# A change to a kernel

A Trainium2 kernel in Tile. Each change is traced through the code before it is run; then its result is given, and at the end why.

## The inputs

From the reference program:

~~~python
D_MODEL = 1024
BATCH = 1
SEQ = 256
DEPTH = 2
GRID_W = 64
CTX_LEN = 256
ATTN_HEAD_DIM = 64
ATTN_HEADS = 8
ATTN_KV_HEADS = 2
ATTN_Q_PER_KV = ATTN_HEADS // ATTN_KV_HEADS
ATTN_WIDTH = ATTN_HEADS * ATTN_HEAD_DIM
ATTN_KV_WIDTH = ATTN_KV_HEADS * ATTN_HEAD_DIM
Q_BLOCK = 128
ROPE_THETA = 10000.0
ROPE_AXIS_DIM = ATTN_HEAD_DIM // 2
GLA_HEADS = 4
GLA_DK = 64
GLA_DV = 128
GLA_K_WIDTH = GLA_HEADS * GLA_DK
GLA_V_WIDTH = GLA_HEADS * GLA_DV
GLA_GATE_RANK = 16
GLA_GATE_TEMP = 16.0
GLA_CHUNK = 64
SGU_GROUPS = 4
SGU_CHUNK = 128
SGU_WIDTH = 512
SGU_GROUP_DIM = SGU_WIDTH // SGU_GROUPS
DEEPNORM_ALPHA = (2 * DEPTH) ** 0.25
DEEPNORM_BETA = (8 * DEPTH) ** -0.25
EPS = 1e-6
SPLIT_SIZES = (
    ATTN_WIDTH, ATTN_KV_WIDTH, ATTN_KV_WIDTH, ATTN_WIDTH,
    GLA_K_WIDTH, GLA_K_WIDTH, GLA_V_WIDTH, GLA_GATE_RANK, GLA_GATE_RANK,
    GLA_V_WIDTH,
    SGU_WIDTH, SGU_WIDTH, SGU_WIDTH,
    D_MODEL, D_MODEL, D_MODEL,
)
PROJ_WIDTH = sum(SPLIT_SIZES)
DN_HEADS = 4
def setup_inputs(seed=0):
    out = dict(first_inputs(seed))
    for name, value in second_inputs(seed + 1).items():
        if name != "x":
            out[name + "_2"] = value
    return out
def setup_inputs(seed=0):
    import zlib
    import numpy as np
    out = dict(_drawn_inputs(seed))
    spreads = {}
    factors = {'ctx': 8.0,
     'c_ctx': 8.0,
     'b_ada': 8.0,
     'attn_q_norm': 8.0,
     'attn_k_norm': 8.0,
     'gla_a2_f': 8.0,
     'gla_ab_f': 8.0,
     'gla_a2_b': 8.0,
     'gla_ab_b': 8.0,
     'gla_o_norm': 64.0,
     'sgu_ln_g': 22.149,
     'sgu_ln_b': 45.73,
     'sgu_b': 42.216,
     'w_br_attn': 7.467,
     'cf_conv_b_2': 5.345,
     'cf_ln_w_2': 3.674,
     'cf_ln_b_2': 8.0,
     'gate_b_2': 8.0,
     'dn_norm_w_2': 3.077}
    for name, (base, spread) in spreads.items():
        noise = np.random.default_rng([zlib.crc32(name.encode()), seed]).standard_normal(out[name].shape)
        drawn = base * np.exp(spread * noise) if base else spread * noise
        out[name] = __import__('jax').numpy.asarray(drawn.astype(out[name].dtype))
    for name, factor in factors.items():
        out[name] = (out[name] * factor).astype(out[name].dtype)
    return out
~~~

## The kernel

This version passes the check below. Parts that the changes do not touch are left out, as marked.

~~~python
import numpy as np
import concourse.bass as bass
import concourse.tile as tile
from concourse import mybir
F32 = mybir.dt.float32
F32R = mybir.dt.float32r
I32 = mybir.dt.int32
U8 = mybir.dt.uint8
AF = mybir.ActivationFunctionType
ALU = mybir.AluOpType
AX = mybir.AxisListType
PSUM = bass.MemoryType.PSUM
P = 128
D = 1024
KT = 8
EPS = 1e-6
ALPHA = float(4.0 ** 0.25)
A_Q, A_K, A_V, A_G = 0, 512, 640, 768
G_Q, G_K, G_V, G_A, G_G = 1280, 1536, 1792, 2304, 2336
S_U, S_V, S_G = 2848, 3360, 3872
M_A, M_G, M_S = 4384, 5408, 6432
Q2, K2, V2, Z_A, AB2, CF_V, CF_G, Z_B, GT2 = 0, 512, 1024, 1536, 2048, 2064, 2576, 3088, 3600
def plan():
# ... lines 24 to 27 left out
    for l in range(2):
        def att():
            for c0 in (A_K, A_Q, A_Q + 256):
                for kk in range(2):
                    keys.append(("mv", "w1", l, c0, kk))
        def sgu():
            for g in range(2):
                for kk in range(2):
                    keys.append(("mv", "w1", l, S_V + 256 * g, kk))
            for c0 in (S_U, S_G):
                for c in range(4):
                    keys.append(("st", "w1", l, c0 + 128 * c))
        def gla(g):
            keys.append(("st", "w1", l, G_K + 128 * g))
            for kk in range(2):
                keys.append(("mv", "w1", l, G_V + 256 * g, kk))
            keys.append(("st", "w1", l, G_Q + 128 * g))
        def gate(c0):
            for c in range(4):
                keys.append(("st", "w1", l, c0 + 128 * c))
        def branch(name, m0):
            for jj in range(4):
                keys.append(("br", name, l, jj))
                keys.append(("st", "w1", l, m0 + 256 * jj))
                keys.append(("st", "w1", l, m0 + 256 * jj + 128))
        att()
        sgu()
        gla(0)
        branch("bs", M_S)
        gate(A_G)
        gla(1)
        branch("ba", M_A)
        gate(G_G)
        branch("bg", M_G)
        for n in ((4, 5) if l == 0 else ()):
            for kp in range(4):
                keys.append(("ada", 0, n, kp))
        for n in (range(6) if l == 0 else ()):
            for kp in range(4):
                keys.append(("ada", 1, n, kp))
        for g in range(4):
            for kk in range(2):
                keys.append(("mv", "wo", l, 256 * g, kk))
    for l in range(2):
        for base in (K2, V2, Q2, CF_V, CF_G, Z_A, Z_B):
            for c in range(4):
                keys.append(("st", "w2", l, base + 128 * c))
        for c in range(16):
            keys.append(("st", "w2", l, GT2 + 128 * c))
        for jj in range(4):
            keys.append(("br", "dn", l, jj))
            keys.append(("br", "cf", l, jj))
        for g in range(4):
            for kk in range(2):
                keys.append(("mv", "wo2", l, 256 * g, kk))
    return keys
PLAN = plan()
INDEX = {k: i for i, k in enumerate(PLAN)}
def piece(key, mats):
    if key[0] == "ada":
        _, l, n, kp = key
        w = mats["ada"][l][kp * 256:(kp + 1) * 256, n * 512:(n + 1) * 512]
        return w.reshape(2, P, 512).transpose(1, 0, 2).reshape(P, 1024)
    if key[0] == "st":
        _, name, l, c0 = key
        return mats[name][l][:, c0:c0 + P].reshape(8, P, P).transpose(1, 0, 2).reshape(P, 1024)
    if key[0] == "mv":
        _, name, l, c0, kk = key
        w = mats[name][l][kk * 512:(kk + 1) * 512, c0:c0 + 256]
        return w.reshape(4, P, 256).transpose(1, 0, 2).reshape(P, 1024)
    _, name, l, jj = key
    w = mats[name][l][:, jj * 256:(jj + 1) * 256]
    return w.reshape(4, P, 2, P).transpose(1, 2, 0, 3).reshape(P, 1024)
COLS = {}
def _cols():
    at = 0
    def put(name, n):
        nonlocal at
        COLS[name] = (at, n)
        at += n
    for l in range(2):
        put(("onorm", l), 1)
        put(("sgug", l), 4)
        put(("sgub", l), 4)
        put(("nw", l), 8)
        put(("qkvw", l), 60)
        put(("dnw", l), 1)
        put(("cfw", l), 124)
        put(("cfb", l), 4)
        put(("cflw", l), 4)
        put(("cflb", l), 4)
        put(("gb", l), 16)
        put(("dt", l), 8)
        put(("al", l), 8)
    put("c", 16)
    return at
NCOL = _cols()
class Builder:
    def __init__(self, nc, tc, io):
        self.nc, self.tc, self.io = nc, tc, io
        self.n = 0
    def nm(self, s):
        self.n += 1
        return f"{s}_{self.n}"
    def t(self, pool, shape, dt=F32, tag=None, bufs=None):
        kw = {"tag": tag}
        if bufs is not None:
            kw["bufs"] = bufs
        return pool.tile(shape, dt, name=self.nm(tag), **kw)
    def big(self, shape, dt=F32):
        return self.bigp.tile(shape, dt, name=self.nm("big"), tag="big")
    def ps(self, shape=(P, 512)):
        return self.psX.tile(list(shape), F32, name=self.nm("px"), tag="px")
    def psg(self, shape=(P, 512)):
        return self.psG.tile(list(shape), F32, name=self.nm("pg"), tag="pg")
    def split(self, h, l, src):
        self.nc.scalar.copy(h, src)
        self.nc.vector.tensor_tensor(l, src, h.bitcast(F32), ALU.subtract)
    def mm(self, out, lhsT, rhs, start, stop):
        self.nc.tensor.matmul(out, lhsT, rhs, start=start, stop=stop)
    def mm3(self, out, lh, ll, rh, rl, start, stop):
        self.mm(out, lh, rh, start, False)
        self.mm(out, lh, rl, False, False)
        self.mm(out, ll, rh, False, stop)
    def tr(self, out, in_):
        k = in_.shape[0]
        self.nc.tensor.transpose(out, in_, self.ident[:k, :k])
    def urgent(self):
        return self.tc.high_priority(offset=3000)
    def weight(self, key, split=True):
        nc = self.nc
        with self.urgent():
            raw = self.t(self.wpool, [P, 1024], tag="raw", bufs=3)
            nc.sync.dma_start(raw, self.io["W"][INDEX[key]])
            h = self.t(self.wpool, [P, 1024], F32R, tag="wh")
            l = self.t(self.wpool, [P, 1024], F32R, tag="wl")
            self.split(h, l, raw)
        return h, l
    def rstd(self, pool, out, x, n):
        nc = self.nc
        sh = self.t(pool, [P, n], I32, tag="nw_s")
        nc.vector.tensor_scalar(sh, x.bitcast(I32), 1, None, ALU.logical_shift_right)
        yi = self.t(pool, [P, n], I32, tag="nw_i")
        nc.vector.tensor_scalar(yi, sh, -1.0, float(0x5f3759df), ALU.mult, ALU.add)
        xh = self.t(pool, [P, n], tag="nw_x")
        nc.vector.tensor_scalar(xh, x, -0.5, None, ALU.mult)
        y = yi.bitcast(F32)
        for it in range(3):
            a = self.t(pool, [P, n], tag="nw_a")
            nc.vector.tensor_tensor(a, y, y, ALU.mult)
            b = self.t(pool, [P, n], tag="nw_b")
            nc.vector.tensor_tensor(b, a, xh, ALU.mult)
            o = out if it == 2 else self.t(pool, [P, n], tag="nw_y")
            nc.vector.scalar_tensor_tensor(o, b, 1.5, y, ALU.add, ALU.mult)
            y = o
    def col(self, name):
        a, n = COLS[name]
        return self.cols[:, a:a + n]
    def gemm_st(self, key, t0, tn, width=P):
        h, l = self.weight(key)
        ps = self.psg()
        out = ps[:, :tn]
        for k in range(KT):
            self.mm3(out, h[:, k * P:(k + 1) * P], l[:, k * P:(k + 1) * P],
                     self.hTh[:, k, t0:t0 + tn], self.hTl[:, k, t0:t0 + tn], k == 0, k == KT - 1)
        return out
    def gemm_mv(self, keys, actT, tiles, evac):
        w = [self.weight(k) for k in keys]
        ah, al = actT
        for i in tiles:
            ps = self.psg()
            out = ps[:, :256]
            for k in range(KT):
                h, l = w[k // 4]
                rh = h[:, (k % 4) * 256:(k % 4 + 1) * 256]
                rl = l[:, (k % 4) * 256:(k % 4 + 1) * 256]
                sh = ah[:, k, i * P:(i + 1) * P]
                sl = al[:, k, i * P:(i + 1) * P]
                self.mm(out, sh, rh, k == 0, False)
                self.mm(out, sl, rh, False, False)
                self.mm(out, sh, rl, False, k == KT - 1)
            with self.urgent():
                evac(i, out)
    def build(self):
        nc, tc, io = self.nc, self.tc, self.io
        with tc.tile_pool(name="const", bufs=1) as cp, \
                tc.tile_pool(name="w", bufs=4) as wpool, \
                tc.tile_pool(name="small", bufs=4) as small, \
                tc.tile_pool(name="psG", bufs=2, space=PSUM) as psG, \
                tc.tile_pool(name="psX", bufs=6, space=PSUM) as psX:
            self.cp, self.wpool, self.small, self.psG, self.psX = cp, wpool, small, psG, psX
            con = cp.tile([P, 6 * P], F32, name="con")
            nc.scalar.dma_start(con, io["con"])
            self.ident, self.U1, self.L1, self.Us, self.Ls, self.ones = (con[:, i * P:(i + 1) * P] for i in range(6))
            self.mask = cp.tile([P, 7, P], U8, name="mask")
            self.cols = cp.tile([P, NCOL], F32, name="cols")
            nc.scalar.dma_start(self.cols, io["cols"])
            self.rope = cp.tile([P, 2, 2, 64], F32, name="rope")
            nc.scalar.dma_start(self.rope, io["rope"])
            self.eps = cp.tile([P, 1], F32, name="eps")
            nc.vector.memset(self.eps, EPS)
            self.one = cp.tile([P, 1], F32, name="one")
            nc.vector.memset(self.one, 1.0)
            self.inv512 = cp.tile([P, P], F32, name="inv512")
            nc.vector.memset(self.inv512, 1.0 / 512.0)
            self.sel = cp.tile([P, 4], F32, name="sel")
            nc.vector.memset(self.sel, 0.0)
            nc.vector.memset(self.sel[:, 0:1], 1.0)
            nc.vector.memset(self.sel[:, 3:4], 1.0)
            cc = self.col("c")
            sg = cp.tile([P, 16], F32, name="csg")
            nc.scalar.activation(sg, cc, AF.Sigmoid)
            self.sc = cp.tile([P, 8, 2], F32, name="sc")
            nc.vector.tensor_tensor(self.sc.rearrange("p a b -> p (a b)"), cc, sg, ALU.mult)
            with tc.tile_pool(name="act", bufs=1) as self.act, tc.tile_pool(name="big", bufs=7) as self.bigp:
                self.first_block()
            with tc.tile_pool(name="act2", bufs=1, reuse_waits="tile") as self.act:
                self.second_block()
            self.xp.release()
    def first_block(self):
        self.hTh = self.t(self.act, [P, KT, 512], F32R, tag="hTh")
        self.hTl = self.t(self.act, [P, KT, 512], F32R, tag="hTl")
        with self.tc.tile_pool(name="start", bufs=1) as sp:
            self.start(sp)
        self.trunk(0)
        self.xp = self.tc.alloc_tile_pool(name="x2", bufs=1, side="right")
        self.x2 = [self.t(self.xp, [P, D], tag=f"x2{i}") for i in range(2)]
        self.trunk(1)
        self.res = self.x2
    def start(self, sp):
        nc, io = self.nc, self.io
        mask = self.t(sp, [P, 7, P], tag="mask")
        nc.gpsimd.dma_start(mask, io["mask"])
        nc.gpsimd.tensor_copy(self.mask, mask)
        xT = self.t(sp, [P, KT, 512], tag="xT")
        nc.scalar.dma_start(xT, io["xT"])
        bada = self.t(sp, [2, 2048], tag="bada")
        nc.scalar.dma_start(bada, io["bada2"])
        sch = self.t(sp, [P, 8, 2], F32R, tag="sch")
        scl = self.t(sp, [P, 8, 2], F32R, tag="scl")
        self.split(sch, scl, self.sc)
        mod = self.t(sp, [P, 16, 2], tag="mod")
        row = self.t(sp, [2, 2048], tag="row")
        for half in range(2):
            pt = self.ps()
            for part in range(2):
                n = 2 * part + half
                ps = self.ps()
                for kp in range(4):
                    wh, wl = self.weight(("ada", 0, n, kp))
                    for k2 in range(2):
                        k = kp * 2 + k2
                        sl = slice(k2 * 512, (k2 + 1) * 512)
                        self.mm3(ps[0:2, :], sch[:, k, :], scl[:, k, :], wh[:, sl], wl[:, sl], k == 0, k == 7)
                r = row[:, n * 512:(n + 1) * 512]
                nc.vector.scalar_tensor_tensor(r, ps[0:2, :], float(part), bada[:, n * 512:(n + 1) * 512], ALU.add, ALU.add)
                for c in range(4):
                    j = part * 4 + c
                    self.tr(pt[:, 2 * j:2 * j + 2], r[:, c * P:(c + 1) * P])
                nc.vector.tensor_copy(mod[:, part * 8 + half * 4:part * 8 + half * 4 + 4, :],
                                      pt[:, part * 8:part * 8 + 8].rearrange("p (a b) -> p a b", b=2))
            for k in range(4 * half, 4 * half + 4):
                v = xT[:, k, 0:256]
                nc.vector.tensor_scalar(v, v, mod[:, 8 + k, 1:2], mod[:, k, 1:2], ALU.mult, ALU.add)
                v = xT[:, k, 256:512]
                nc.scalar.activation(v, v, AF.Identity, bias=mod[:, k, 0:1], scale=mod[:, 8 + k, 0:1])
                self.split(self.hTh[:, k, :], self.hTl[:, k, :], xT[:, k, :])
    def trunk(self, l):
        nc, tc, io = self.nc, self.tc, self.io
        self.T0, self.TN = (0, 512) if l == 0 else (256, 256)
        self.tiles = [0, 1, 2, 3] if l == 0 else [2, 3]
        TN = self.TN
        with tc.tile_pool(name=f"m{l}", bufs=1) as mp:
            self.mp = mp
            self.yraw_a = self.big([P, 4, TN])
            self.yraw_g = self.big([P, 4, TN])
            if l == 0:
                self.m = [self.big([P, 4, TN]) for _ in range(2)]
            else:
                m = self.big([P, 8, TN])
                self.m = [m[:, 0:4], m[:, 4:8]]
            self.decay_inputs(l)
            with tc.tile_pool(name=f"sgu{l}", bufs=1) as sp:
                self.attention(l)
                self.sgu(l, sp)
            self.gla(l, 0)
            self.branch(l, "bs", M_S, 0)
            self.gate_y(l, A_G, self.yraw_a)
            if l == 0:
                with tc.tile_pool(name="ada", bufs=1, reuse_waits="tile") as dp:
                    self.gla(l, 1)
                    self.adaln(dp)
            else:
                self.gla(l, 1)
            self.branch(l, "ba", M_A, 1)
            self.gate_y(l, G_G, self.yraw_g)
            with tc.tile_pool(name=f"late{l}", bufs=1, reuse_waits="tile") as lp:
                self.lp = lp
                self.mh = self.t(lp, [P, 8, TN], F32R, tag="mh")
                self.ml = self.t(lp, [P, 8, TN], F32R, tag="ml")
                self.branch(l, "bg", M_G, 2)
                self.out_ln(l)
    def sgu(self, l, sp):
        nc, tc, io = self.nc, self.tc, self.io
        T0, TN = self.T0, self.TN
        nt = len(self.tiles)
        wsT = self.t(sp, [P, 4, P], tag="wsT")
        nc.gpsimd.dma_start(wsT, io["sguw"][l])
        bs = self.t(sp, [P, 4, P], tag="bs")
        nc.gpsimd.dma_start(bs, io["sgub"][l])
        sv = self.big([P, nt, 512])
        for g in range(2):
            def evac(i, ps, g=g):
                nc.scalar.copy(sv[:, self.tiles.index(i), g * 256:(g + 1) * 256], ps)
            self.gemm_mv([("mv", "w1", l, S_V + 256 * g, kk) for kk in range(2)], (self.hTh, self.hTl), self.tiles, evac)
        mv = self.t(sp, [P, nt, 2], tag="mv")
        for i in range(nt):
            st = self.t(self.small, [P, 6], tag="st")
            nc.vector.bn_stats(st, sv[:, i, :])
            nc.vector.bn_aggr(mv[:, i, :], st)
        ve = self.t(sp, [P, nt], tag="ve")
        nc.vector.tensor_scalar(ve, mv[:, :, 1], EPS, None, ALU.add)
        rs = self.t(sp, [P, nt], tag="rs")
        self.rstd(self.small, rs, ve, nt)
        for i in range(nt):
            nc.vector.tensor_scalar(sv[:, i, :], sv[:, i, :], mv[:, i, 0:1], rs[:, i:i + 1], ALU.subtract, ALU.mult)
        su = self.big([P, 4, TN])
        for c in range(4):
            ps = self.gemm_st(("st", "w1", l, S_U + P * c), T0, TN)
            with self.urgent():
                nc.scalar.copy(su[:, c, :], ps)
        pr = self.ps()
        self.mm(pr, self.ones, wsT.rearrange("p a b -> p (a b)"), True, True)
        gcol, bcol = self.col(("sgug", l)), self.col(("sgub", l))
        for g in range(4):
            base = bs[:, g, :]
            nc.vector.scalar_tensor_tensor(base, pr[:, g * P:(g + 1) * P], bcol[:, g:g + 1], base, ALU.mult, ALU.add)
        for g in range(4):
            pm = self.ps()
            for i in range(nt):
                self.mm(pm[:, i * P:(i + 1) * P], sv[:, i, g * P:(g + 1) * P], wsT[:, g, :], True, True)
            mix = self.t(sp, [P, nt, P], tag="mix")
            nc.vector.scalar_tensor_tensor(mix, pm[:, :TN].rearrange("p (a b) -> p a b", b=P), gcol[:, g:g + 1],
                                           bs[:, g:g + 1, :].to_broadcast([P, nt, P]), ALU.mult, ALU.add)
            nc.vector.tensor_tensor(su[:, g, :], su[:, g, :], mix.rearrange("p a b -> p (a b)"), ALU.mult)
        self.gate_y(l, S_G, su)
    def gate_y(self, l, c0, y):
        nc = self.nc
        self.yh = self.big([P, 4, self.TN], F32R)
        self.yl = self.big([P, 4, self.TN], F32R)
        for c in range(4):
            ps = self.gemm_st(("st", "w1", l, c0 + P * c), self.T0, self.TN)
            sl = self.t(self.mp, [P, self.TN], tag="th", bufs=3)
            with self.urgent():
                nc.scalar.activation(sl, ps, AF.Silu)
            nc.vector.tensor_tensor(sl, sl, y[:, c, :], ALU.mult)
            self.split(self.yh[:, c, :], self.yl[:, c, :], sl)
    def branch(self, l, name, m0, which):
        nc = self.nc
        TN = self.TN
        for jj in range(4):
            wh, wl = self.weight(("br", name, l, jj))
            for j2 in range(2):
                j = jj * 2 + j2
                pg = self.gemm_st(("st", "w1", l, m0 + P * j), self.T0, TN)
                th = self.t(self.mp, [P, TN], tag="th", bufs=3)
                with self.urgent():
                    nc.scalar.activation(th, pg, AF.Tanh, scale=0.5)
                pb = self.psg()[:, :TN]
                for k in range(4):
                    o = (j2 * 4 + k) * P
                    self.mm3(pb, wh[:, o:o + P], wl[:, o:o + P], self.yh[:, k, :], self.yl[:, k, :], k == 0, k == 3)
                m_ = self.m[j // 4][:, j % 4, :]
                with self.urgent():
                    if which == 0:
                        nc.vector.scalar_tensor_tensor(m_, th, 1.0, pb, ALU.add, ALU.mult)
                    else:
                        nc.vector.scalar_tensor_tensor(th, th, 1.0, pb, ALU.add, ALU.mult)
# ... lines 406 to 408 left out
    def attention(self, l):
        nc, tc, io = self.nc, self.tc, self.io
        T0, TN = self.T0, self.TN
        with tc.tile_pool(name=f"att{l}", bufs=1, reuse_waits="tile") as ap:
            wr = self.t(ap, [P, 2, 64], tag="wr")
# ... lines 414 to 434 left out
            def evac(i, ps):
                nc.scalar.copy(kv[i], ps)
            self.gemm_mv([("mv", "w1", l, A_K, kk) for kk in range(2)], (self.hTh, self.hTl), range(4), evac)
            for g in range(2):
                def evac(i, ps, g=g):
                    nc.scalar.copy(qkv[i][:, g * 256:(g + 1) * 256], ps)
# ... lines 441 to 491 left out
            for i in self.tiles:
                nk = 256 if i < 2 else 512
                for pr in range(4):
# ... lines 495 to 531 left out
                    for a in range(2):
                        nc.scalar.copy(self.yraw_a[64 * a:64 * a + 64, pr, tt:tt + P], pv[:, a * P:(a + 1) * P])
    def decay_inputs(self, l):
        nc, io = self.nc, self.io
        halves = self.halves = [(0, 512)] if l == 0 else [(0, 256), (256, 256)]
        self.paT = self.t(self.mp, [33, 512], tag="paT")
        nc.vector.memset(self.paT[32:33, :], 1.0)
        raw = self.t(self.wpool, [P, 256], tag="raw", bufs=3)
        nc.gpsimd.dma_start(raw, io["wga"][l])
        wah = self.t(self.wpool, [P, 256], F32R, tag="wh")
        wal = self.t(self.wpool, [P, 256], F32R, tag="wl")
        self.split(wah, wal, raw)
        for (a, n) in halves:
            pa = self.psg()[:, :n]
            for k in range(KT):
                self.mm3(pa[0:32], wah[:, k * 32:(k + 1) * 32], wal[:, k * 32:(k + 1) * 32],
                         self.hTh[:, k, a:a + n], self.hTl[:, k, a:a + n], k == 0, k == KT - 1)
            with self.urgent():
                nc.scalar.copy(self.paT[0:32, a:a + n], pa[0:32])
    def gla(self, l, hp):
        nc, tc, io = self.nc, self.tc, self.io
        T0, TN = self.T0, self.TN
        nt = len(self.tiles)
        with tc.tile_pool(name=f"gla{l}{hp}", bufs=1, reuse_waits="tile") as gp:
# ... lines 556 to 569 left out
            def evac(i, ps):
                nc.scalar.copy(v[:, i, :], ps)
            self.gemm_mv([("mv", "w1", l, G_V + 256 * hp, kk) for kk in range(2)], (self.hTh, self.hTl), range(4), evac)
            q = self.t(gp, [P, 2, TN], tag="q")
            ps = self.gemm_st(("st", "w1", l, G_Q + P * hp), T0, TN)
            with self.urgent():
                for hh in range(2):
# ... lines 577 to 603 left out
            S = self.t(gp, [P, 4, 2, P], tag="S")
# ... lines 605 to 610 left out
            up = self.t(gp, [P, 4, 2, P], tag="ab")
            for i2 in range(2):
                w_ = self.t(gp, [P, 2, 256], tag="kdec")
                for h in range(2):
                    for i in range(2):
                        nc.scalar.activation(w_[:, h, i * P:(i + 1) * P], c4[:, h, 2 * i2 + i, :], AF.Exp,
                                             bias=cl[:, h, 2 * i2 + i:2 * i2 + i + 1], scale=-1.0)
                nc.vector.tensor_tensor(w_, w_, kd[:, :, i2 * 256:(i2 + 1) * 256], ALU.mult)
                pt = self.ps()
                for i in range(2):
                    for h in range(2):
                        o = (i * 2 + h) * P
                        self.tr(pt[:, o:o + P], w_[:, h, i * P:(i + 1) * P])
                kt = self.t(gp, [P, 512], tag="kt")
                nc.scalar.copy(kt, pt)
                pu = self.ps()
                for i in range(2):
                    for h in range(2):
                        o = (i * 2 + h) * P
                        self.mm(pu[:, o:o + P], kt[:, o:o + P], v[:, 2 * i2 + i, h * P:(h + 1) * P], True, True)
                nc.scalar.copy(up[:, 2 * i2:2 * i2 + 2].rearrange("p a b c -> p (a b c)"), pu)
            for (rows, order) in ((slice(0, 64), (0, 1, 2, 3)), (slice(64, 128), (1, 0, 3, 2))):
                nc.gpsimd.memset(S[rows, order[0]], 0.0)
                nc.scalar.copy(S[rows, order[1]], up[rows, order[0]])
                for n in (1, 2):
                    i, nx = order[n], order[n + 1]
                    for h in range(2):
                        nc.vector.scalar_tensor_tensor(S[rows, nx, h, :], S[rows, i, h, :], de[rows, h, i:i + 1],
                                                       up[rows, i, h, :], ALU.mult, ALU.add)
            onorm = self.col(("onorm", l))
            oraw = self.t(gp, [P, nt, 2, P], tag="ab")
            ss = self.t(gp, [P, nt, 2], tag="ss")
            for n, i in enumerate(self.tiles):
                tt = i * P - T0
                cv = c[:, :, i * P:(i + 1) * P]
                qv = q[:, :, tt:tt + P]
                kv = kd[:, :, i * P:(i + 1) * P]
                att = self.t(gp, [P, 2, P], tag="att", bufs=2)
                p0 = self.ps()
                for a in range(2):
                    self.mm(p0[:, a * P:(a + 1) * P], kd[:, a, i * P:(i + 1) * P], q[:, a, tt:tt + P], True, True)
                nc.vector.tensor_tensor(att, p0[:, :256].rearrange("p (a b) -> p a b", a=2),
                                        self.ident[:, None, :].to_broadcast([P, 2, P]), ALU.mult)
                for levs in (range(0, 4), range(4, 7)):
                    nl = len(levs)
                    e = self.t(gp, [P, nl, 2, P], tag="e", bufs=2)
                    for li, lev in enumerate(levs):
                        B = 1 << lev
                        src = cv.rearrange("p h (n b) -> p h n b", b=2 * B)
                        dst = e[:, li].rearrange("p h (n b) -> p h n b", b=2 * B)
                        nc.vector.tensor_tensor(dst, src, src[:, :, :, B - 1:B].to_broadcast([P, 2, P // (2 * B), 2 * B]), ALU.subtract)
                    ef = e.rearrange("p l h t -> p (l h t)")
                    nc.scalar.activation(ef, ef, AF.Abs)
                    nc.scalar.activation(ef, ef, AF.Exp, scale=-1.0)
                    qe = self.t(gp, [P, nl, 2, P], tag="qe")
                    nc.vector.tensor_tensor(qe, e, qv[:, None].to_broadcast([P, nl, 2, P]), ALU.mult)
                    for li, lev in enumerate(levs):
                        B = 1 << lev
                        w = qe[:, li].rearrange("p h (n b) -> p (h n) b", b=2 * B)
                        nc.gpsimd.memset(w[0:64, :, 0:B], 0.0)
                        nc.gpsimd.memset(w[64:128, :, B:2 * B], 0.0)
                    nc.vector.tensor_tensor(e, e, kv[:, None].to_broadcast([P, nl, 2, P]), ALU.mult)
                    for li, lev in enumerate(levs):
                        pa = self.ps()
                        for a in range(2):
                            self.mm(pa[:, a * P:(a + 1) * P], e[:, li, a, :], qe[:, li, a, :], True, True)
                        nc.vector.copy_predicated(att, self.mask[:, lev, None, :].to_broadcast([P, 2, P]),
                                                  pa[:, :256].rearrange("p (a b) -> p a b", a=2))
                ec = self.t(gp, [P, 2, P], tag="ec")
                nc.scalar.activation(ec, cv, AF.Exp)
                nc.vector.tensor_tensor(ec, ec, qv, ALU.mult)
                po = self.ps()
                for h in range(2):
                    o = po[:, h * P:(h + 1) * P]
                    self.mm(o, att[:, h, :], v[:, i, h * P:(h + 1) * P], True, False)
                    self.mm(o, ec[:, h, :], S[:, i, h, :], False, True)
                nc.scalar.copy(oraw[:, n].rearrange("p a b -> p (a b)"), po[:, :256])
                sq = self.t(gp, [P, 2, P], tag="sq")
                nc.scalar.activation(sq.rearrange("p a b -> p (a b)"), po[:, :256], AF.Square)
                nc.vector.tensor_reduce(ss[:, n], sq, AX.X, ALU.add)
            ssf = ss.rearrange("p a b -> p (a b)")
            nc.vector.tensor_scalar(ssf, ssf, 1.0 / 128.0, EPS, ALU.mult, ALU.add)
            rs = self.t(gp, [P, 2 * nt], tag="rs")
            self.rstd(self.small, rs, ssf, 2 * nt)
            of = oraw.rearrange("p n h t -> p (n h) t")
            nc.vector.tensor_tensor(of, of, rs[:, :, None].to_broadcast([P, 2 * nt, P]), ALU.mult)
            for n2 in range(nt // 2):
                pt = self.ps()
                for h in range(2):
                    for n in range(2):
                        self.tr(pt[:, (h * 2 + n) * P:(h * 2 + n + 1) * P], oraw[:, 2 * n2 + n, h, :])
                nc.scalar.activation(self.yraw_g[:, 2 * hp:2 * hp + 2, n2 * 256:(n2 + 1) * 256],
                                     pt.rearrange("p (a b) -> p a b", a=2), AF.Copy, scale=onorm)
    def adaln(self, lp):
        nc, tc, io = self.nc, self.tc, self.io
        self.g0 = self.big([P, 2, D])
        self.g1 = self.big([P, D])
        self.mod1 = self.t(self.cp, [P, 16, 2], tag="mod1")
        for (l, n) in [(0, 4), (0, 5)] + [(1, n) for n in range(6)]:
            vs = (0,) if l == 1 and n >= 4 else (0, 1)
            bp = self.t(lp, [P, 512], tag="bp")
            nc.gpsimd.memset(bp, 0.0)
            nc.gpsimd.dma_start(bp[0:1, :], io["bada"][l:l + 1, n * 512:(n + 1) * 512])
            acc = {v: self.t(lp, [P, 512], tag=f"acc{v}") for v in vs}
            for kp in range(4):
                raw = self.t(self.wpool, [P, 1024], tag="raw", bufs=3)
                nc.sync.dma_start(raw, io["W"][INDEX[("ada", l, n, kp)]])
                for k2 in range(2):
                    k = 2 * kp + k2
                    for v in vs:
                        nc.vector.scalar_tensor_tensor(acc[v], raw[:, k2 * 512:(k2 + 1) * 512], self.sc[:, k, v:v + 1],
                                                       bp if k == 0 else acc[v], ALU.mult, ALU.add)
            off = (n % 2) * 512
            if n >= 4:
                for v in vs:
                    ps = self.ps()
                    self.mm(ps, self.ones, acc[v], True, True)
                    dst = (self.g0[:, v] if l == 0 else self.g1)[:, off:off + 512]
                    nc.scalar.activation(dst, ps, AF.Copy, scale=0.5)
            else:
                ps = self.ps()
                for v in vs:
                    self.mm(ps[0:2, :], self.sel[:, 2 * v:2 * v + 2], acc[v], v == 0, v == 1)
                row = self.t(lp, [2, 512], tag="arow")
                nc.scalar.activation(row, ps[0:2, :], AF.Copy, bias=float(n // 2))
                pt = self.ps()
                for c in range(4):
                    self.tr(pt[:, 2 * c:2 * c + 2], row[:, c * P:(c + 1) * P])
                nc.scalar.copy(self.mod1[:, 4 * n:4 * n + 4, :], pt[:, 0:8].rearrange("p (a b) -> p a b", b=2))
    def out_ln(self, l):
        nc, tc, io = self.nc, self.tc, self.io
        lp = self.lp
        T0, TN = self.T0, self.TN
        pgb = self.big([P, 2, D])
        nc.gpsimd.dma_start(pgb[:, 0], io["postg"][l])
        nc.gpsimd.dma_start(pgb[:, 1], io["postb"][l])
        if l == 0:
            rx = [self.big([P, 2, D]) for _ in range(2)]
            r = {i: rx[i // 2][:, i % 2] for i in range(4)}
            for i in range(4):
                nc.gpsimd.dma_start(r[i], io["xtok"][i])
            self.res = [r[2], r[3]]
        else:
            r = {2: self.res[0], 3: self.res[1]}
        st = {i: self.t(lp, [P, 4, 6], tag=f"st{i}") for i in self.tiles}
        gate = [self.g0[:, 1], self.g0[:, 0]] if l == 0 else [None, self.g1]
        for g in range(4):
            def evac(i, ps, g=g):
                i = i + T0 // P
                sl = slice(g * 256, (g + 1) * 256)
                t_ = self.t(lp, [P, 256], tag="ot", bufs=2)
                nc.vector.tensor_tensor(t_, ps, gate[i // 2][:, sl], ALU.mult)
                nc.vector.scalar_tensor_tensor(r[i][:, sl], r[i][:, sl], ALPHA, t_, ALU.mult, ALU.add)
                nc.vector.bn_stats(st[i][:, g, :], r[i][:, sl])
            self.gemm_mv([("mv", "wo", l, 256 * g, kk) for kk in range(2)], (self.mh, self.ml), range(len(self.tiles)), evac)
        for i in self.tiles:
            mv = self.t(self.small, [P, 2], tag="mv")
            nc.vector.bn_aggr(mv, st[i])
            ve = self.t(self.small, [P, 1], tag="ve")
            nc.vector.tensor_scalar(ve, mv[:, 1:2], EPS, None, ALU.add)
            rs = self.t(self.small, [P, 1], tag="rs")
            self.rstd(self.small, rs, ve, 1)
            nc.vector.tensor_scalar(r[i], r[i], mv[:, 0:1], rs, ALU.subtract, ALU.mult)
            nc.vector.tensor_tensor(r[i], r[i], pgb[:, 0], ALU.mult)
            nc.vector.tensor_tensor(r[i] if l == 0 else self.x2[i - 2], r[i], pgb[:, 1], ALU.add)
            if l == 0:
                v = 1 if i < 2 else 0
                for b in range(2):
                    pt = self.ps()
                    for c in range(4):
                        self.tr(pt[:, c * P:(c + 1) * P], r[i][:, (b * 4 + c) * P:(b * 4 + c + 1) * P])
                    h = self.t(lp, [P, 4, P], tag="h", bufs=2)
                    for c in range(4):
                        k = b * 4 + c
                        if b:
                            nc.vector.tensor_scalar(h[:, c], pt[:, c * P:(c + 1) * P], self.mod1[:, 8 + k, v:v + 1], self.mod1[:, k, v:v + 1], ALU.mult, ALU.add)
                        else:
                            nc.scalar.activation(h[:, c], pt[:, c * P:(c + 1) * P], AF.Identity,
                                                 bias=self.mod1[:, k, v:v + 1], scale=self.mod1[:, 8 + k, v:v + 1])
                    self.split(self.hTh[:, b * 4:b * 4 + 4, i * P:(i + 1) * P], self.hTl[:, b * 4:b * 4 + 4, i * P:(i + 1) * P], h)
    def second_block(self):
        nc, tc, io = self.nc, self.tc, self.io
        for l in range(2):
            self.hybrid(l)
        with tc.tile_pool(name="fin", bufs=1) as fp:
            fw = self.t(fp, [P, D], tag="fw")
            nc.gpsimd.dma_start(fw, io["finw"])
            for i in range(2):
                rs = self.rms_col(fp, self.res[i])
                o = self.t(fp, [P, D], tag="o", bufs=2)
                nc.vector.scalar_tensor_tensor(o, self.res[i], rs, fw, ALU.mult, ALU.mult)
                nc.sync.dma_start(io["out"][i], o)
    def rms_col(self, pool, x):
        nc = self.nc
        sq = self.t(pool, [P, D], mybir.dt.bfloat16, tag="rsq")
        ss = self.t(self.small, [P, 1], tag="rss")
        nc.scalar.activation(sq, x, AF.Square, accum_out=ss)
        nc.vector.tensor_scalar(ss, ss, 1.0 / D, EPS, ALU.mult, ALU.add)
        rs = self.t(self.small, [P, 1], tag="rrs")
        self.rstd(self.small, rs, ss, 1)
        return rs
    def hybrid(self, l):
        nc, tc, io = self.nc, self.tc, self.io
        self.T0, self.TN = 0, 256
        T = 256
        self.hTh = self.t(self.act, [P, KT, T], F32R, tag="hTh")
        self.hTl = self.t(self.act, [P, KT, T], F32R, tag="hTl")
        with tc.tile_pool(name=f"hy{l}", bufs=1) as hp:
            nw = self.col(("nw", l))
            for i in range(2):
                rs = self.rms_col(hp, self.res[i])
                xs = self.t(hp, [P, D], tag="xs")
                nc.vector.tensor_scalar(xs, self.res[i], rs, None, ALU.mult)
                for b in range(2):
                    pt = self.ps()
                    for c in range(4):
                        self.tr(pt[:, c * P:(c + 1) * P], xs[:, (b * 4 + c) * P:(b * 4 + c + 1) * P])
                    for c in range(4):
                        k = b * 4 + c
                        h = self.hTh[:, k, i * P:(i + 1) * P]
                        nc.scalar.activation(h, pt[:, c * P:(c + 1) * P], AF.Copy, scale=nw[:, k:k + 1])
                        nc.vector.scalar_tensor_tensor(self.hTl[:, k, i * P:(i + 1) * P], pt[:, c * P:(c + 1) * P], nw[:, k:k + 1],
                                                       h.bitcast(F32), ALU.mult, ALU.subtract)
            yah = self.t(hp, [P, 4, T], F32R, tag="yah")
            yal = self.t(hp, [P, 4, T], F32R, tag="yal")
            ybh = self.t(hp, [P, 4, T], F32R, tag="ybh")
            ybl = self.t(hp, [P, 4, T], F32R, tag="ybl")
            za = self.t(hp, [P, 4, T], tag="za")
            tg = self.t(hp, [P, 8, 2, T], tag="tg")
            hb = self.t(hp, [P, 16], tag="hb")
            nc.vector.tensor_scalar(hb, self.col(("gb", l)), 0.5, None, ALU.mult)
            with tc.tile_pool(name=f"cf{l}", bufs=1, reuse_waits="tile") as fp:
                with tc.tile_pool(name=f"dn{l}", bufs=1, reuse_waits="tile") as dp:
                    self.delta(l, dp, za, yah, yal)
# ... lines 845 to 849 left out
            mp = self.tc.alloc_tile_pool(name=f"mo{l}", bufs=1, reuse_waits="tile")
# ... lines 851 to 867 left out
                def evac(i, ps, g=g):
                    x = self.res[i][:, g * 256:(g + 1) * 256]
                    nc.vector.scalar_tensor_tensor(x, ps, 0.5, x, ALU.mult, ALU.add)
                self.gemm_mv([("mv", "wo2", l, 256 * g, kk) for kk in range(2)], (mh, ml), range(2), evac)
            mp.release()
    def conv(self, out, src, w, taps, n):
        nc = self.nc
        nc.vector.tensor_scalar(out, src[:, 0:n], w[:, 0:1], None, ALU.mult)
        for i in range(1, taps):
            nc.vector.scalar_tensor_tensor(out, src[:, i:i + n], w[:, i:i + 1], out, ALU.mult, ALU.add)
    def delta(self, l, dp, za, yah, yal):
        nc, tc, io = self.nc, self.tc, self.io
        T = 256
# ... lines 881 to 895 left out
        a_, b_ = ab[:, :, 0:8], ab[:, :, 8:16]
        nc.vector.tensor_tensor(a_, a_, self.col(("dt", l))[:, None, :].to_broadcast([P, 2, 8]), ALU.add)
        e1 = self.t(dp, [P, 2, 8], tag="e1")
        nc.scalar.activation(e1, a_, AF.Abs)
# ... lines 900 to 954 left out
        for dr in range(2):
# ... lines 956 to 961 left out
            for n, i in enumerate(order):
# ... lines 963 to 986 left out
                W = self.t(dp, [P, 4, P], tag="W", bufs=2)
# ... lines 988 to 991 left out
                for h in range(4):
                    self.tr(pu[:, h * P:(h + 1) * P], eA[:, h, :])
                m0 = self.mask[:, 0, None, :].to_broadcast([P, 4, P])
                nc.vector.copy_predicated(W, m0, pu.rearrange("p (a b) -> p a b", a=4))
                nc.vector.copy_predicated(Tm, m0, eA)
                for lev in range(1, 7):
                    pu = self.ps()
                    for h in range(4):
                        self.mm(pu[:, h * P:(h + 1) * P], eA[:, h, :], W[:, h, :], True, True)
                    U = self.t(dp, [P, 4, P], tag="U")
# ... lines 1002 to 1076 left out
    def conformer(self, l, fp, ybh, ybl):
        nc, tc, io = self.nc, self.tc, self.io
        T = 256
# ... lines 1080 to 1119 left out
def lay_out(inp):
# ... lines 1121 to 1123 left out
    W = np.empty((len(PLAN), P, 1024), np.float32)
# ... lines 1125 to 1133 left out
    def put(name, v):
        at, n = COLS[name]
        cols[:, at:at + n] = v
    for l in range(2):
# ... lines 1138 to 1147 left out
        put(("gb", l), f["gate_b_2"][l].reshape(16, P).T)
        put(("dt", l), f["dt_bias_2"][l].reshape(1, 8))
        put(("al", l), f["a_log_2"][l].reshape(1, 8))
    put("c", np.stack([f["c"][0].reshape(8, P), f["c_ctx"].reshape(8, P)], axis=-1).transpose(1, 0, 2).reshape(P, 16))
# ... lines 1152 to 1182 left out
    a["rope"] = np.ascontiguousarray(rope.astype(np.float32))
    return a
def kernel(**inputs):
    import concourse.bacc as bacc
    from concourse.bass_utils import run_bass_kernel_spmd
    arrays = lay_out(inputs)
    nc = bacc.Bacc("TRN2", target_bir_lowering=False, num_devices=1)
    io = {}
    for name, v in arrays.items():
        io[name] = nc.dram_tensor(f"in_{name}", v.shape, mybir.dt.from_np(v.dtype), kind="ExternalInput").ap()
    out = nc.dram_tensor("out_y", (256, D), F32, kind="ExternalOutput").ap()
    io["out"] = out.rearrange("(i p) d -> i p d", p=P)
    with tile.TileContext(nc) as tc:
        Builder(nc, tc, io).build()
    r = run_bass_kernel_spmd(nc, [{f"in_{k}": v for k, v in arrays.items()}], core_ids=[0])
    return r.results[0]["out_y"].reshape(1, 256, D)
~~~

## The check

Each version is built for the chip and then run in the instruction-level simulator with its race detector on. The run must end, and the outputs must be finite and agree with the reference within bounds. A version can fail by a data race, a semaphore race, a deadlock, NaN or inf, wrong values, a read of memory that it has not written, or a refusal by the build. The simulator fills memory that was never written with NaN and refuses most reads of bytes that still belong to an earlier tile. Tile gives a tile its slot at its first write; tiles of one tag take their slots in the order in which the code first writes them, while other ready work may be reordered; a deadlock over slots is found when the kernel is built.

## Change 1, to the kernel above

~~~diff
--- before.py
+++ after.py
@@ -134,7 +134,9 @@
         if bufs is not None:
             kw["bufs"] = bufs
         return pool.tile(shape, dt, name=self.nm(tag), **kw)
-    def big(self, shape, dt=F32):
+    def big(self, shape, dt=F32, tag=None):
+        if tag:
+            return self.bigp.tile(shape, dt, name=self.nm(tag), tag=tag, bufs=1)
         return self.bigp.tile(shape, dt, name=self.nm("big"), tag="big")
     def ps(self, shape=(P, 512)):
         return self.psX.tile(list(shape), F32, name=self.nm("px"), tag="px")
@@ -239,7 +241,7 @@
             nc.scalar.activation(sg, cc, AF.Sigmoid)
             self.sc = cp.tile([P, 8, 2], F32, name="sc")
             nc.vector.tensor_tensor(self.sc.rearrange("p a b -> p (a b)"), cc, sg, ALU.mult)
-            with tc.tile_pool(name="act", bufs=1) as self.act, tc.tile_pool(name="big", bufs=7) as self.bigp:
+            with tc.tile_pool(name="act", bufs=1) as self.act, tc.tile_pool(name="big", bufs=3) as self.bigp:
                 self.first_block()
             with tc.tile_pool(name="act2", bufs=1, reuse_waits="tile") as self.act:
                 self.second_block()
@@ -299,12 +301,12 @@
         TN = self.TN
         with tc.tile_pool(name=f"m{l}", bufs=1) as mp:
             self.mp = mp
-            self.yraw_a = self.big([P, 4, TN])
-            self.yraw_g = self.big([P, 4, TN])
+            self.yraw_a = self.big([P, 4, TN], tag="ya")
+            self.yraw_g = self.big([P, 4, TN], tag="yg")
             if l == 0:
-                self.m = [self.big([P, 4, TN]) for _ in range(2)]
+                self.m = [self.big([P, 4, TN], tag=f"m{i}") for i in range(2)]
             else:
-                m = self.big([P, 8, TN])
+                m = self.big([P, 8, TN], tag="m0")
                 self.m = [m[:, 0:4], m[:, 4:8]]
             self.decay_inputs(l)
             with tc.tile_pool(name=f"sgu{l}", bufs=1) as sp:
~~~

### Trace

1. The diff, hunk by hunk.
 - `big()` gains `tag=None`. With a tag it returns a tile of that tag from `self.bigp` with `bufs=1`; without one it still uses tag `"big"`.
 - The pool `big` goes from `bufs=7` to `bufs=3`, which sets the slots of tag `"big"`.
 - In `trunk`, `yraw_a` takes tag `ya`, `yraw_g` takes `yg`, the two `m` tiles of layer 0 take `m0` and `m1`, and the `[P, 8, TN]` tile of layer 1 takes `m0`. No shape, index, PSUM bank or semaphore line changes.

2. Space. `[P, 4, 512]` in F32 is 4·512·4 = 8192 bytes per partition. Before: 7 · 8192 = 57344. After: `ya`, `yg`, `m0`, `m1` at 8192 each is 32768, and three `"big"` slots add 24576, for 57344 again. In layer 1 `ya` and `yg` are `[P, 4, 256]`, 4096 bytes, and `m0` is `[P, 8, 256]`, 8192 bytes; all fit the maximum of their tag. The total is unchanged.

3. Do the four named tiles suffer from a single slot each? Within layer 0 each tag is taken once. In layer 1 the new `ya` tile must wait for the last reader of the old one, `nc.vector.tensor_tensor(sl, sl, y[:, c, :], ALU.mult)` in `gate_y(l, A_G, self.yraw_a)`, which is earlier work. `yg` waits likewise on `gate_y(l, G_G, ...)`. `m0` waits on the layer 0 tile's last reader, in or after `branch(..., "bg", M_G, 2)`; lines 406 to 408 are left out, but `out_ln` reads `mh` and `ml` rather than `m`. Every one of these waits points backward, so the named tags carry no cycle of their own.

4. Tag `"big"` in layer 0, first tiles. `sgu` makes `sv` (slot 1) and `su` (slot 2). `gate_y(l, S_G, su)` then runs `self.yh = self.big(...)` and `self.yl = self.big(...)`. `yh` takes slot 3. `yl` needs a slot: `sv` is last read by `self.mm(pm[:, i * P:(i + 1) * P], sv[:, i, g * P:(g + 1) * P], ...)`, ahead of this gate, so slot 1 comes free. Live are `su`, `yh`, `yl`: three. This fits exactly. Attention's left-out lines could only add users, and are not counted.

5. Next, `branch(l, "bs", M_S, 0)` reads that first pair. `gate_y(l, A_G, self.yraw_a)` makes a second pair. `su` is finished with, so the new `yh` takes slot 2; the new `yl` takes one that `bs` gives back. After `bs` only the second pair is live: two of three slots.

6. `adaln` comes next in code order: `self.g0 = self.big([P, 2, D])` and `self.g1 = self.big([P, D])`. The first is written by `nc.scalar.activation(dst, ps, AF.Copy, scale=0.5)` at `(0, 4)` and takes the third slot. The second is written first at `(1, 4)`. Live then would be `yh`, `yl`, `g0`, `g1`: four against three. Is that alone a cycle? The second pair is read by `branch(l, "ba", M_A, 1)`, which comes later in code, takes no `"big"` tile and reads neither `g0` nor `g1`. Other ready work may be reordered, so `ba` could be scheduled while the write of `g1` waits, and could release the pair. This point may merely delay; it does not decide.

7. Before the change the same point had, among seven slots, `yraw_g`, `m` twice, `yh`, `yl`, `g0`, `g1`. That is seven, because `yraw_a` had already been released after its gate and its slot returned to the shared tag. The split ties that slot to `ya`, where no tile of tag `"big"` can use it. So the seventh slot that `g1` relied on is gone even though the bytes are equal.

8. Follow on past `ba`, granting the favourable order. `g0` and `g1` hold two slots. Who reads them last? In `out_ln`, `gate = [self.g0[:, 1], self.g0[:, 0]] if l == 0 else [None, self.g1]`. `g0` is read by layer 0's `evac`, and `g1` only by layer 1's `evac`. Then `gate_y(l, G_G, self.yraw_g)` makes a third pair. `self.split(self.yh[:, c, :], self.yl[:, c, :], sl)` writes `yh` first: it takes the third slot. `yl` needs a fourth.

9. What could release one for that `yl`? `yh` is read by `branch(l, "bg", M_G, 2)` through `self.mm3(pb, wh, wl, self.yh[:, k, :], self.yl[:, k, :], ...)`, whose second product needs `yl`. `g0` is released after layer 0's `evac`, which uses a product of `mh` and `ml`; those follow from `m`, completed by `bg`, which needs `yl`. `g1` is released only in layer 1, later still. All three holders wait for the tile that waits for them. Tiles of one tag are first written in code order, so `g0` and `g1` cannot be placed after the pair. This is a closed cycle.

10. Would a different order escape it? Suppose, against the rule, that the third pair went before `g1`: then `bg` could finish. `out_ln` at layer 0 then makes `pgb` and two `rx` tiles. `pgb` is read at `nc.vector.tensor_tensor(r[i], r[i], pgb[:, 0], ALU.mult)` after every `evac`. `rx[0]` and `rx[1]` both hold rows through the four `evac` rounds together with `g0`. With `g1` that is five live tiles on three slots, and without `g1` still four. The old version had five of seven there, as the `m` tiles no longer counted. No order fits.

11. Remaining places. Layer 1 keeps `g1` plus `sv`, `su`, `yh`, `yl`: with `g1` held, `su`, `yh`, `yl` make four, again above three. `rx[1]`, the residual behind `self.res = [r[2], r[3]]`, adds one more. This is the same fault, met later.

12. Weighing. Space is equal, the named tags wait only on past work, and no access loses its ordering. The demand on tag `"big"` reaches four live tiles at the third `gate_y` of layer 0, with two of them held until `out_ln`. It is independent of schedule and the left-out lines can only raise the count. A cycle over slots is found while the kernel is built, before any value is computed. The forecast is a deadlock.

Verdict before the run: it deadlocks (chance of passing: 2 in 100).

### Result

The version deadlocked.

~~~text
DeadlockException: Deadlock detected!
Tile big_932_4815 (needed by I-4851, InstTensorTensor from kernel.py::147) is waiting for a slot of tag 'big' of pool 'big' (bufs=3); all of that tag's slots are held by big_796_4126, big_797_4127, big_931_4814.
Tile th_952_4955 (needed by I-4956, InstActivation from kernel.py::384) is waiting for a slot of tag 'th' of pool 'm0' (bufs=3); all of that tag's slots are held by th_937_4847, th_942_4883, th_947_4919.
Tile pg_963_5004 (needed by I-5005, InstMatmult from kernel.py::149) is waiting for a slot of tag 'pg' of pool 'psG' (bufs=2); all of that tag's slots are held by pg_951_4930, pg_961_4977.
Tile wh_980_5129 (needed by I-5131, InstTensorCopy from kernel.py::146) is waiting for a slot of tag 'wh' of pool 'w' (bufs=4); all of that tag's slots are held by wh_956_4967, wh_965_5023, wh_971_5073, wh_974_5079.
Tile raw_994_5233 (needed by I-5234, InstDMACopy from kernel.py::163) is waiting for a slot of tag 'raw' of pool 'w' (bufs=3); all of that tag's slots are held by raw_979_5127, raw_985_5177, raw_988_5183.
If the tiles on a line above must be live at the same time, raise bufs= for their tag or give some of them another tag.
  line 1197, in kernel: with tile.TileContext(nc) as tc:
~~~

## Trying a fix

Steps 8 and 9 found it. `big_932` is the third pair's `yl`, first written by the subtract in `split` (line 147). Its holders `big_796`, `big_797` and `big_931` are `g0`, `g1` and `yh`. Steps 10 and 11 name later shortages, mended here too.

~~~diff
--- before.py
+++ after.py
@@ -354,5 +354,5 @@
         for i in range(nt):
             nc.vector.tensor_scalar(sv[:, i, :], sv[:, i, :], mv[:, i, 0:1], rs[:, i:i + 1], ALU.subtract, ALU.mult)
-        su = self.big([P, 4, TN])
+        su = self.big([P, 4, TN], tag="yg")
         for c in range(4):
             ps = self.gemm_st(("st", "w1", l, S_U + P * c), T0, TN)
@@ -706,5 +706,5 @@
     def adaln(self, lp):
         nc, tc, io = self.nc, self.tc, self.io
-        self.g0 = self.big([P, 2, D])
+        self.g0 = self.big([P, 2, D], tag="ya")
         self.g1 = self.big([P, D])
         self.mod1 = self.t(self.cp, [P, 16, 2], tag="mod1")
@@ -744,9 +744,9 @@
         lp = self.lp
         T0, TN = self.T0, self.TN
-        pgb = self.big([P, 2, D])
+        pgb = self.big([P, 2, D], tag="yg")
         nc.gpsimd.dma_start(pgb[:, 0], io["postg"][l])
         nc.gpsimd.dma_start(pgb[:, 1], io["postb"][l])
         if l == 0:
-            rx = [self.big([P, 2, D]) for _ in range(2)]
+            rx = [self.big([P, 2, D], tag=f"m{i}") for i in range(2)]
             r = {i: rx[i // 2][:, i % 2] for i in range(4)}
             for i in range(4):
~~~

`g0` follows `yraw_a`, `su` precedes `yraw_g`, `pgb` follows it, and the `rx` tiles follow `m`; each waits only on earlier work. `m1` is free to keep `rx[1]` through layer 1. Tag `big` then needs at most `g1` and one pair, or `g1` and `sv` with a turning pair. The pool stays at 57344 bytes. The risk is a `big` tile in attention's left-out lines, since `g1` leaves two slots in layer 1. Chance of passing: 85 in 100.

The patched version passed the check.

The run confirms that the four retagged allocations close the deadlock under the simulator's check; the patched version was not run on a chip. The patch cures the fault at 57344 bytes. In it each `rx` load must await the last use of the `m` tile whose tag it shares. No hunk was tested alone, so the mends for steps 10 and 11 are not proven separately. The feared `big` tile in attention's left-out lines caused no failure.

## Why change 1 failed

The rule is in the description of the check and in the message: the live tiles of one tag cannot exceed its slots, and tiles of one tag are first written in code order. The first kernel had seven shared slots, just enough at that gate, because `yraw_a` gave its slot back to the shared tag.

On a chip. The build stops while the instructions are being ordered, so no program exists and nothing reaches a chip.

The trace in hindsight. Steps 8 and 9 decided it, and they hold. The byte total of step 2 recounts to 57344 on both sides, and step 7's old count is seven.

Step 6 left open whether `ba` could run while `g1` waits. The message shows `g1` in its slot and the third gate reached. Steps 3 and 9 lean on left-out lines for how `mh` and `ml` follow from `m`, and step 4 sets attention's unseen tiles aside.

The later shortages of steps 10 and 11 were never met in a run of their own. The patched version has neither: `g0`, `pgb` and both `rx` tiles left the tag, and moving `su` to `yg` makes room for the `g1` that stays in it through layer 1.

To carry over. When a shared tag is split into named tags with the same total bytes, recount the live tiles of the remaining tag at each allocation, including tiles that outlive their phase, such as `g1` and `rx[1]`. Then check that a named slot such a tile borrows is not wanted by later work that must run before that tile's last use.
